# A change to a kernel

A Trainium2 kernel in raw Bass. Each change is traced through the code before it is run; then its result is given, and at the end why.

## The inputs

From the reference program:

~~~python
D_MODEL = 1024
BATCH = 1
SEQ = 256
DEPTH = 2
N_EVEN = (DEPTH + 1) // 2
N_ODD = DEPTH // 2
DIFF_HEADS = 4
DIFF_QK_DIM = 64
DIFF_V_DIM = 2 * DIFF_QK_DIM
ATTN_Q_BLOCK = 128
MOBA_HEADS = 4
MOBA_HEAD_DIM = 128
MOBA_BLOCK = 256
MOBA_TOPK = 3
MOBA_Q_CHUNK = 64
DIFF_QK_W = DIFF_HEADS * 2 * DIFF_QK_DIM
DIFF_V_W = DIFF_HEADS * DIFF_V_DIM
MOBA_W = MOBA_HEADS * MOBA_HEAD_DIM
HY_IN_W = 2 * DIFF_QK_W + DIFF_V_W + 3 * MOBA_W
HY_MIX_W = DIFF_V_W + MOBA_W
GLA_HEADS = 4
GLA_K_W = D_MODEL // 2
GLA_V_W = D_MODEL
GLA_DK = GLA_K_W // GLA_HEADS
GLA_DV = GLA_V_W // GLA_HEADS
GLA_GATE_RANK = 16
GLA_GATE_NORM = 16.0
GLA_CHUNK = 64
GLA_IN_W = 2 * GLA_K_W + 2 * GLA_V_W + GLA_GATE_RANK
D_FF = 4 * D_MODEL
ROPE_THETA = 10000.0
LN_EPS = 1e-5
RMS_EPS = 1e-5
DEEPNORM_ALPHA = (2 * DEPTH) ** 0.25
DEEPNORM_BETA = (8 * DEPTH) ** -0.25
N_MIXERS = 2
N_ATTN_LAYERS = (DEPTH + 1) // 2
N_POOL_LAYERS = DEPTH // 2
GRID_W = 64
EPS = 1e-6
HEAD_DIM = 64
N_KV_HEADS = 4
def setup_inputs(seed=0):
    out = dict(first_inputs(seed))
    for name, value in second_inputs(seed + 1).items():
        if name != "x":
            out[name + "_2"] = value
    return out
def setup_inputs(seed=0):
    import zlib
    import numpy as np
    out = dict(_drawn_inputs(seed))
    spreads = {}
    factors = {'diff_subln': 8.0,
     'gla_b_gate': 8.0,
     'gla_norm': 8.0,
     'attn_norm_2': 3.687,
     'attn_q_gain_2': 8.0,
     'attn_k_gain_2': 7.687,
     'xattn_norm_2': 7.551,
     'mem_norm_2': 5.282,
     'ffn_conv_b_2': 2.941}
    for name, (base, spread) in spreads.items():
        noise = np.random.default_rng([zlib.crc32(name.encode()), seed]).standard_normal(out[name].shape)
        drawn = base * np.exp(spread * noise) if base else spread * noise
        out[name] = jnp.asarray(drawn.astype(out[name].dtype))
    for name, factor in factors.items():
        out[name] = (out[name] * factor).astype(out[name].dtype)
    return out
~~~

## The kernel

This version passes the check below. Parts that the changes do not touch are left out, as marked.

~~~python
from contextlib import ExitStack
import numpy as np
import concourse.bass as bass
from concourse import mybir
from concourse.alu_op_type import AluOpType as ALU
ACT = mybir.ActivationFunctionType
AX = mybir.AxisListType.X
F32 = mybir.dt.float32
F32R = mybir.dt.float32r
BF16 = mybir.dt.bfloat16
U8 = mybir.dt.uint8
P = 128
D = 1024
T = 256
TT = T // P
# ... lines 16 to 30 left out
CH = 512
# ... lines 32 to 38 left out
C_IDENT = 0
# ... lines 40 to 45 left out
A_NAT = 0
# ... lines 47 to 50 left out
QK_SQ, QK_TMP, QK_P, QK_PT = 3072, 4096, 3072, 4096
# ... lines 52 to 60 left out
        self.s0, self.f0, self.r0 = Stage.slabs, Stage.frees, Stage.readies
# ... lines 62 to 67 left out
def plan():
    Stage.slabs = Stage.frees = Stage.readies = 0
    st = {}
# ... lines 71 to 95 left out
    for name, stage in st.items():
        if name in PREPS:
            stage.prep = PREPS.index(name)
    return st, Stage.slabs
# ... lines 100 to 106 stand in the diff
            "xattn_w_o", "ffn_w_up", "ffn_w_down"]
QK_HEADS = [(16, 4), (0, 8), (8, 8)]
def xn_count(name, t=TT - 1):
    return 2 * XNS.index(name) + t + 1
def x_count(name, t=TT - 1):
    return 2 * XS.index(name) + t + 1
def norm_count(name, t=TT - 1):
    return 2 * NORMS.index(name) + t + 1
def at(i, step, k):
    return k if i is None else i * step + k
def build(nc, d):
    st, S = plan()
    out = d["out"]
    with ExitStack() as ctx:
        def sb(name, shape, dt=F32):
            return ctx.enter_context(nc.sbuf_tensor(name, shape, dt))
        def sem(name):
            return ctx.enter_context(nc.semaphore(name))
# ... lines 125 to 129 left out
        X = sb("X", [P, TT, D])
        xn = sb("xn", [P, TT, D])
# ... lines 132 to 153 left out
        mx = sb("mx", [P, TT, 24])
        nb = sb("nb", [P, TT, 24])
        rs = sb("rs", [P, TT, 24])
        rr = sb("rr", [P, TT, 24])
        qsc = sb("qsc", [P, TT, 2, 16])
        pall = ctx.enter_context(nc.psum_tensor("ps", [P, 8, CH], F32))
        ps = [pall[:, i, :] for i in range(8)]
        xh, xl = xhl[:, :, 0, :], xhl[:, :, 1, :]
        ident = con[:, C_IDENT:C_IDENT + P]
# ... lines 163 to 169 left out
        def ar(col, *dims):
            n = int(np.prod(dims))
            v = arena[:, col:col + n]
            if len(dims) == 2:
                v = v.rearrange("p (a b) -> p a b", b=dims[1])
            elif len(dims) == 3:
                v = v.rearrange("p (a b c) -> p a b c", b=dims[1], c=dims[2])
            return v
# ... lines 178 to 192 left out
        def bank2(b):
            return ps[b].rearrange("p (a t) -> p a t", t=T)
        def bank4(b):
            return ps[b].rearrange("p (a t) -> p a t", t=P)
# ... lines 197 to 203 stand in the diff
            return v.rearrange("p h (n a s) -> p (h n) a s", a=2, s=s)
        raw_loaded = [sem(f"raw_loaded{i}") for i in range(LOWS)]
        wh_ready = sem("wh_ready")
        wl_ready = sem("wl_ready")
        slab_used = sem("slab_used")
        bank_free = sem("bank_free")
        bank_ready = sem("bank_ready")
        tr_done = sem("tr_done")
        xh_done = sem("xh_done")
# ... lines 213 to 233 left out
        xn_ready = sem("xn_ready")
# ... lines 235 to 242 left out
        scores_ready = sem("scores_ready")
        nb_ready = sem("nb_ready")
        exp_done = sem("exp_done")
        moba_free = sem("moba_free")
        diff_w = sem("diff_w")
        pT_ready = sem("pT_ready")
# ... lines 249 to 255 stand in the diff
        hid_sq = sem("hid_sq")
        hid_hi = sem("hid_hi")
        hid_lo = sem("hid_lo")
# ... lines 259 to 282 left out
        fill_done = sem("fill_done")
# ... lines 284 to 293 left out
        HY_PAIRS = []
        for t in range(TT):
            HY_PAIRS += [("diff", t, h) for h in range(4)] + [("moba", t, j) for j in range(2)]
        QK_PAIRS = [("gqa", t, j) for t in range(TT) for j in range(4)]
        XA_PAIRS = [("x", t, j) for j in range(2) for t in range(TT)]
        Q_HY, Q_QK = 0, len(HY_PAIRS)
        Q_XA = [Q_QK + len(QK_PAIRS), Q_QK + len(QK_PAIRS) + len(XA_PAIRS)]
        SCALE = {"diff": 64 ** -0.5, "moba": 128 ** -0.5, "gqa": 64 ** -0.5, "x": 256 ** -0.5}
        HY_FILLS = [(None, 0), (None, 2), ("diff", 0), ("diff", 2)] + [(None, b) for b in (8, 10, 12, 14)]
        QK_FILLS = [(None, b) for b in (8, 10, 0, 2, 4, 6)]
        def cols(kind, j):
            return {"diff": 2 * j, "moba": 8 + 2 * j, "gqa": 4 * j, "x": 2 * j}[kind]
        def key_pairs(kind, j):
            if j < 2:
                return qk[:, 4 + 2 * j:6 + 2 * j, :]
# ... lines 309 to 316 stand in the diff
            return bank2(slot)[:, :, 0:w]
        def gqa_pT(q):
            return qk[:, 12:16, :].rearrange("p a b -> p (a b)") if q % 2 else con[:, C_ROPE_D:C_ALL]
        def out_bank(kind, t, j):
            if kind == "diff":
# ... lines 322 to 329 stand in the diff
        def pbuf(kind):
            return {"diff": (HY_P, HY_PT), "moba": (HY_P, HY_PT), "gqa": (QK_P, QK_PT), "x": (XA_P, XA_PT)}[kind]
        GAINS = ["mem_norm0", "ln_mix_g0", "ln_mix_b0", "ln_ffn_g0", "ln_ffn_b0", "ln_mix_g1", "ln_mix_b1", "ln_ffn_g1", "ln_ffn_b1",
# ... lines 333 to 335 left out
        def _(sp):
# ... lines 337 to 349 left out
            for t in range(TT):
                sp.wait_ge(xn_ready, xn_count("final", t))
                sp.dma_start(out[0, t * P:(t + 1) * P, :], xn[:, t, :]).then_inc(out_done, 16)
            sp.wait_ge(out_done, 16 * TT)
        @block.gpsimd
        def _(pool):
# ... lines 356 to 359 left out
            def small(dst, src):
                nc.gpsimd.dma_start(dst, src).then_inc(small_loaded, 16)
            order = [0]
            def step(ins):
                order[0] += 1
                ins.then_inc(pool_order, 1)
                pool.wait_ge(pool_order, order[0])
            def norm(name, nh, scale, eps, ln=False, col=0):
                for t in range(TT):
                    pool.wait_ge(var_ready, norm_count(name, t))
                    dst = rmem[:, t:t + 1] if name == "mem" else rstd[:, t, col:col + nh]
                    src = mv[:, t, 1:2] if ln else var[:, t, col:col + nh]
# ... lines 372 to 389 left out
            for l in range(2):
                for a in range(4):
                    src = d["ffn_conv_w"][l, a] if a < 3 else d["ffn_conv_b"][l]
# ... lines 393 to 468 left out
        def _(act):
            order = [0]
            def step(ins):
                order[0] += 1
                ins.then_inc(act_order, 1)
                act.wait_ge(act_order, order[0])
# ... lines 475 to 481 left out
            def prep(name, base=0, ts=range(TT)):
                for t in ts:
                    for half in range(2):
                        act.wait_ge(tr_done, 4 * PREPS.index(name) + 2 * t + half + 1)
                        nc.scalar.activation(xh[:, 4 * half:4 * half + 4, t * P:(t + 1) * P], bank4(tr_bank(t, half, base, name)), ACT.Copy)\
                            .then_inc(xh_done, 1)
# ... lines 488 to 502 left out
            def rms_stats(src, w, v, ts=range(TT), junk=xn):
                for t in ts:
                    act.wait_ge(w, v(t))
                    nc.scalar.activation(junk[:, t, :], src[:, t, :], ACT.Square, accum_out=var[:, t, 0:1]).then_inc(var_ready, 1)
            def mem_prep(l):
                for t in range(TT):
                    for half in range(2):
                        act.wait_ge(mem_T, 4 * l + 2 * t + half + 1)
                        nc.scalar.activation(mT[:, 4 * half:4 * half + 4, 0, t * P:(t + 1) * P], bank4(4 + t + 2 * half), ACT.Copy).then_inc(mem_hi, 1)
            def fill_out(gap, k=0):
                i = FILL_GAPS.index(gap) + k
                l, kind, j = FILLS[i]
                act.wait_ge(slab_used, st["fill" + gap].s0 + k + 1)
                if i and i < 4:
                    act.wait_ge(kv_stored, 16 * i)
                dst = ar(XA_V, TT, D)[:, :, j * T:(j + 1) * T] if kind == "v" else xk[:, 2:4, :] if (l, j) == (1, 1) else kv_out
                nc.scalar.activation(dst, bank2(FILL_BANK[i]), ACT.Copy).then_inc(fill_done, 1)
                if i < 4:
                    act.wait_ge(fill_done, i + 1)
                    nc.scalar.dma_start(kv[i], kv_out.rearrange("p a t -> p (a t)")).then_inc(kv_stored, 16)
# ... lines 523 to 542 left out
            def softmax(pairs, q0, beside=None, before=None):
                def copy_pT(q):
                    kind, t, j = pairs[q - q0]
                    if kind != "diff":
                        return
                    w = width(kind, t)
                    act.wait_ge(pT_ready, q + 1)
                    if q >= 2:
                        act.wait_ge(pv_done, q - 1)
                    nc.scalar.activation(ar(HY_PT, 2, CH)[:, q % 2, 0:w], ps[ring(kind) + q % 2][:, 0:w], ACT.Copy).then_inc(wT_copied, 1)
                for q, (kind, t, j) in enumerate(pairs, q0):
                    w = width(kind, t)
                    pa, pt = pbuf(kind)
                    c = cols(kind, j)
# ... lines 557 to 568 stand in the diff
                    if q > q0:
                        copy_pT(q - 1)
                    if beside:
                        beside(q - q0)
            def ffn(name, base):
# ... lines 574 to 576 left out
                def group(g, i=None):
                    up = s0 + 2 * g - 1 if g else s0
                    act.wait_ge(slab_used, at(i, TURN, up + 1))
                    nc.scalar.activation(r[:, g % 2].rearrange("p (a t) -> p a t", t=T), halves(2 * (g % 2))[1], ACT.Copy).then_inc(up_low, 1)
                    act.wait_ge(hid_sq, at(i, TURN // 2, base + g + 1))
                    nc.scalar.activation(hh[:, g % 2, :, :].rearrange("p k t -> p (k t)"), h[:, g % 2, :], ACT.Copy).then_inc(hid_hi, 1)
# ... lines 583 to 597 left out
            def conv(name, l, base, cbase):
# ... lines 599 to 602 left out
                def mid(part, dst, ft, e, i):
                    act.wait_ge(bank_free, at(i, 8, stage.f0 + 4 + e + 1))
                    for a in range(2):
                        f = at(i, 8, ft + a)
                        ins = nc.scalar.activation(dst[:, a, :], u[:, part, a, :], ACT.Identity,
                                                   scale=cw[:, l, 1, bass.ds(f, 1)], bias=cw[:, l, 3, bass.ds(f, 1)])
                    ins.then_inc(conv_mid, 1)
                def group(g, i=None):
                    up = s0 + 3 * g - 1 if g else s0
                    act.wait_ge(slab_used, at(i, 12, up + 1))
                    if g:
                        act.wait_ge(conv_tap, at(i, 16, 2 * (cbase + 2 * g - 1)))
                    nc.scalar.activation(u[:, 0], halves(0)[1], ACT.Copy).then_inc(up_low, 1)
                    mid(0, cg[:, g % 2], 2 * g, 2 * g, i)
                    split(up + LOOKAHEAD, i, 12)
                    act.wait_ge(conv_tap, at(i, 16, 2 * (cbase + 2 * g + 1)))
                    nc.scalar.activation(sg[:, g % 2, :], cg[:, g % 2].rearrange("p a t -> p (a t)"), ACT.Silu).then_inc(gate_act, 1)
                    act.wait_ge(slab_used, at(i, 12, up + 2))
                    if g:
                        act.wait_ge(conv_tap, at(i, 16, 2 * (cbase + 2 * g)))
                    nc.scalar.activation(u[:, 1], halves(2)[1], ACT.Copy).then_inc(up_low, 1)
# ... lines 624 to 651 left out
            nat = ar(A_NAT, TT, 3072)
            def copy_nat(c):
                copy_a(g, (c, 2 * c), lambda t: nat[:, t, c * CH:(c + 1) * CH],
                       scale={0: SCALE["diff"], 2: SCALE["moba"]}.get(c, 1.0))
# ... lines 656 to 724 left out
            for t in range(TT):
# ... lines 726 to 728 left out
                if t == 0:
                    act.wait_ge(lv_ready, 17)
                    nc.scalar.activation(ar(GL_A01, 4, P), bank4(4), ACT.Copy).then_inc(a01_done, 1)
# ... lines 732 to 771 left out
            nat = ar(A_NAT, TT, 1536)
            for c, (h0, nh) in enumerate(QK_HEADS):
                splits(g, 2 * c, 2 * c + 2)
                copy_a(g, (c, 2 * c), lambda t: nat[:, t, QKV_COLS[c]:QKV_COLS[c] + CH], base=4)
                for t in range(TT):
                    e = 2 * c + t
                    act.wait_ge(bank_free, g.f0 + 4 + e + 1)
                    if e >= 2:
                        act.wait_ge(var_ready, norm_count("qk_k", 0) + e - 2)
                    nc.scalar.activation(ar(QK_SQ, 2, CH)[:, e % 2, 0:64 * nh], nat[:, t, 64 * h0:64 * (h0 + nh)], ACT.Square).then_inc(sq_done, 1)
                if c == 1:
                    blocks(8, QK_FILLS, 0, (0,))
            blocks(8, QK_FILLS, 0, (2,))
# ... lines 785 to 792 stand in the diff
            mem_prep(1)
            splits(st["wo"], 1, 2)
            rms_stats(X, x_ready, x_at("wo"), (0,))
            splits(st["wo"], 2, 3)
            rms_stats(X, x_ready, x_at("wo"), (1,))
            for l in range(2):
# ... lines 799 to 806 left out
                def exps_x(k):
                    _, t, j = XA_PAIRS[k]
                    q = Q_XA[l] + k
                    act.wait_ge(nb_ready, q + 1)
                    if k >= 2:
                        act.wait_ge(pT_ready, q - 1)
                    for u in range(2):
                        h = 2 * j + u
                        ins = nc.scalar.activation(ar(XA_P, 2, 2, T)[:, q % 2, u, :], bank2(k % 2)[:, u, :], ACT.Exp,
                                                   bias=nb[:, t, h:h + 1], accum_out=rs[:, t, h:h + 1])
                    ins.then_inc(exp_done, 1)
# ... lines 818 to 863 left out
        def _(dve):
            order = [0]
            def step(ins):
                order[0] += 1
                ins.then_inc(dve_order, 1)
            def sync():
                dve.wait_ge(dve_order, order[0])
# ... lines 871 to 879 left out
            def prep(name, base=0, ts=range(TT)):
                for t in ts:
                    for half in range(2):
                        dve.wait_ge(xh_done, 4 * PREPS.index(name) + 2 * t + half + 1)
                        part = slice(4 * half, 4 * half + 4), slice(t * P, (t + 1) * P)
                        nc.vector.tensor_tensor(xl[:, part[0], part[1]], bank4(tr_bank(t, half, base, name)), xh[:, part[0], part[1]].bitcast(F32),
                                                ALU.subtract).then_inc(bank_free, 1)
# ... lines 887 to 903 left out
            def mem_prep(l):
                for t in range(TT):
                    for half in range(2):
                        dve.wait_ge(mem_hi, 4 * l + 2 * t + half + 1)
                        part = slice(4 * half, 4 * half + 4), slice(t * P, (t + 1) * P)
                        nc.vector.tensor_tensor(mT[:, part[0], 1, part[1]], bank4(4 + t + 2 * half), mT[:, part[0], 0, part[1]].bitcast(F32),
                                                ALU.subtract).then_inc(mem_lo, 1)
# ... lines 911 to 937 left out
            def ln_ffn(l, f):
                w = wait_ffn(st[f"ffn{l}"].s0 + 2 * SQ_GROUPS, f)
                gg, bb = gain(f"ln_ffn_g{l}"), gain(f"ln_ffn_b{l}")
                for t in range(TT):
                    for c in range(2):
                        cs = slice(c * CH, (c + 1) * CH)
                        w(c, t)
                        step(nc.vector.scalar_tensor_tensor(X[:, t, cs], X[:, t, cs], ALPHA, ps[4 + 2 * c + t][:, :], ALU.mult, ALU.add,
                                                            accum_out=lnsum[:, t, c:c + 1]))
# ... lines 947 to 986 left out
            def rms_apply(name, gain_name, src=X, dst=xn, done=xn_ready, ts=range(TT)):
                gg = gain(gain_name)
                for t in ts:
                    dve.wait_ge(rstd_ready, norm_count(name, t))
                    nc.vector.scalar_tensor_tensor(dst[:, t, :], src[:, t, :], rstd[:, t, 0:1], gg, ALU.mult, ALU.mult).then_inc(done, 1)
# ... lines 992 to 1004 left out
            def softmax(pairs, q0, after, first=None):
                def post(q):
                    kind, t, j = pairs[q - q0]
                    w = width(kind, t)
                    if kind == "diff":
                        c = cols(kind, j)
                        p = ar(pbuf(kind)[0], 2, 2, T)[:, q % 2]
                        dve.wait_ge(exp_done, q + 1)
                        step(nc.vector.reciprocal(rr[:, t, c + 1:c + 2], rs[:, t, c + 1:c + 2]))
                        sync()
                        step(nc.vector.scalar_tensor_tensor(rr[:, t, c:c + 1], rs[:, t, c:c + 1], rr[:, t, c + 1:c + 2], lam[:, 2:3],
                                                            ALU.mult, ALU.mult))
                        sync()
                        nc.vector.scalar_tensor_tensor(p[:, 0, 0:w], p[:, 1, 0:w], rr[:, t, c:c + 1], p[:, 0, 0:w],
                                                       ALU.mult, ALU.add).then_inc(diff_w, 1)
                    else:
# ... lines 1021 to 1044 stand in the diff
                        post(q - 1)
                    if q >= q0 + 3:
                        after(q - q0 - 3)
                post(q0 + len(pairs) - 1)
                for k in range(len(pairs) - 3, len(pairs)):
                    after(k)
            def heads_out(dst, src, col, n, w, t):
                return nc.vector.tensor_tensor(dst.rearrange("p (h w) -> p h w", w=w), src.rearrange("p (h w) -> p h w", w=w),
                                               rr[:, t, col:col + n].unsqueeze(2).to_broadcast([P, n, w]), ALU.mult)
# ... lines 1054 to 1064 left out
            def ffn(name, base, lbase):
# ... lines 1066 to 1068 left out
                def group(g, i=None):
                    r2 = r[:, g % 2].rearrange("p (a t) -> p a t", t=T)
                    dve.wait_ge(up_low, at(i, TURN // 2, lbase + g + 1))
                    nc.vector.tensor_tensor(r2, halves(2 * (g % 2))[0], r2, ALU.add).then_inc(bank_free, 1)
                    dve.wait_ge(bank_free, at(i, TURN // 2, stage.f0 + 4 + g + 1))
                    nc.vector.scalar_tensor_tensor(h[:, g % 2, :], r[:, g % 2, :], 0.0, r[:, g % 2, :], ALU.max, ALU.mult).then_inc(hid_sq, 1)
                    dve.wait_ge(hid_hi, at(i, TURN // 2, base + g + 1))
# ... lines 1076 to 1092 left out
            def conv(name, l, base, cbase, lbase):
# ... lines 1094 to 1097 left out
                def sums(part, e, i):
                    dve.wait_ge(up_low, at(i, 8, lbase + e + 1))
# ... lines 1100 to 1149 left out
            nat = ar(A_NAT, TT, 3072)
# ... lines 1151 to 1206 left out
                step(nc.vector.tensor_tensor(dst, bank4(out_bank("diff", t, 0)), rstd[:, t, 0:4].unsqueeze(2).to_broadcast([P, 4, P]), ALU.mult))
# ... lines 1208 to 1305 left out
            nat = ar(A_NAT, TT, 1536)
            def head_sums(c, t):
                h0, nh = QK_HEADS[c]
                dve.wait_ge(sq_done, 2 * TT + 2 * c + t + 1)
                nc.vector.tensor_reduce(var[:, t, h0:h0 + nh], ar(QK_SQ, 2, CH)[:, t, 0:64 * nh].rearrange("p (h w) -> p h w", w=64),
                                        AX, ALU.add).then_inc(var_ready, 1)
# ... lines 1312 to 1342 left out
            for c in (1, 2):
# ... lines 1344 to 1347 left out
                for t in range(TT):
                    dve.wait_ge(bank_free, g.f0 + 4 + 2 * c + t + 1)
# ... lines 1350 to 1357 left out
            def query_scales(name, h0):
                for t in range(TT):
                    dve.wait_ge(rstd_ready, norm_count(name, t))
                    for a, scale in enumerate((SCALE["gqa"], -SCALE["gqa"])):
                        step(nc.vector.tensor_scalar(qsc[:, t, a, h0:h0 + 8], rstd[:, t, h0:h0 + 8], scale, None, ALU.mult))
                sync()
            def after_first():
                blocks(8, QK_FILLS, 4, (5,))
# ... lines 1366 to 1381 stand in the diff
            residual_rms(st["wo"], "xattn0", "xattn_norm0")
            for l in range(2):
                if l == 0:
                    prep("xq0")
                    splits(st["wo"], 3, 4)
# ... lines 1387 to 1389 left out
                def most_x(k):
                    _, t, j = XA_PAIRS[k]
                    dve.wait_ge(scores_ready, Q_XA[l] + k + 1)
                    nc.vector.tensor_reduce(nb[:, t, 2 * j:2 * j + 2], bank2(k % 2), AX, ALU.max, negate=True).then_inc(nb_ready, 1)
                def copy_x(k):
# ... lines 1395 to 1405 stand in the diff
                    if j == 1:
                        ins.then_inc(xn_ready, 1)
                for j in range(3):
# ... lines 1409 to 1431 left out
                else:
                    w = wait_a(st["xo1"])
# ... lines 1434 to 1472 left out
        def _(pe):
            def slab(s, i=None, step=0):
                pe.wait_ge(wl_ready, at(i, step, s + 1))
            def prep(src, w, v, base=0, warm=0, ts=range(TT), pairs=None):
                for t in ts:
                    if t and warm:
                        stay_warm(warm, 4)
                    pe.wait_ge(w, v(t))
                    for half in range(2):
                        for k in range(4):
                            c = (4 * half + k) * P
                            ins = nc.tensor.transpose(ps[tr_bank(t, half, base, pairs)][:, k * P:(k + 1) * P], src[:, t, c:c + P], ident)
                        ins.then_inc(tr_done, 1)
# ... lines 1486 to 1488 left out
            def chunk_a(stage, c, j, free=None, base=0, between=None, x=(xh, xl)):
                for half in range(2):
# ... lines 1491 to 1496 left out
                    for t, ks in ((0, (0, 1)), (1, (0, 1)), (0, (2, 3)), (1, (2, 3))) if s < 2 else [(t, range(4)) for t in range(TT)]:
                        if s < 2 and (t, ks[0]) == (0, 2):
                            slab(s)
                        if half == 0:
                            pe.wait_ge(bank_free, (stage.f0 if free is None else free) + 2 * c + t + 1)
                        if free is None and c == 0:
                            pe.wait_ge(bank_free, stage.f0 + (4 if half else 2 * t + 1))
# ... lines 1504 to 1509 left out
                            ins = nc.tensor.matmul(o, x[1][:, kt, ts], wa[:, k, :], start=False, stop=(kt == KT - 1))
                        if half == 1 and t == 0 and 3 in ks:
                            ins.then_inc(bank_ready, 1)
# ... lines 1513 to 1529 stand in the diff
                                pe.wait_ge(bank_free, stage.f0 + 2 * t + half + 1)
                            wa, wb = pair(s, CH)
                            o = ps[2 * c + t][:, :]
                            for k in range(4):
                                kt = 4 * half + k
                                nc.tensor.matmul(o, xh[:, kt, ts], wa[:, k, :], start=(kt == 0), stop=False)
                                nc.tensor.matmul(o, xh[:, kt, ts], wb[:, k, :], start=False, stop=False)
                                ins = nc.tensor.matmul(o, xl[:, kt, ts], wa[:, k, :], start=False, stop=(kt == KT - 1))
                            if t == 1:
                                ins.then_inc(slab_used, 1)
                        if t == 0:
                            ins.then_inc(bank_ready, 1)
            def mem_prep(l):
                pe.wait_ge(mem_normed, 2 * l + 2)
                for t in range(TT):
                    for half in range(2):
                        for k in range(4):
                            c = (4 * half + k) * P
                            ins = nc.tensor.transpose(ps[4 + t + 2 * half][:, k * P:(k + 1) * P], mem[l][:, t, c:c + P], ident)
                        ins.then_inc(mem_T, 1)
# ... lines 1550 to 1761 left out
            def scores(q, bank, kind, t, j):
                w = width(kind, t)
                if kind == "x":
                    pe.wait_ge(bank_free, st[f"xq{int(q >= Q_XA[1])}"].f0 + 4 + 2 * (j + 1))
                ts = slice(t * P, (t + 1) * P)
                both = score_bank(kind, bank, w)
                if kind in ("diff", "moba"):
                    nc.tensor.matmul(bank2(bank)[:, :, ts], identbf, maskbf.unsqueeze(1).to_broadcast([P, 2, P]), start=True, stop=False, skip_group_check=True)
                if kind == "diff":
                    ins = nc.tensor.matmul(both, qk[:, j, ts], key_pairs(kind, j)[:, :, 0:w], start=False, stop=True, skip_group_check=True)
                elif kind == "gqa":
                    for a in range(2):
                        for u in range(2):
                            hs = slice(64 * u, 64 * u + 64)
                            ins = nc.tensor.matmul(both[:, a, u, :], qk[hs, 2 * j + a, ts], qk[hs, 8 + j, :], start=True, stop=True)
                else:
                    for u in range(2):
                        o = bank2(bank)[:, u, 0:w]
                        if kind == "moba":
                            ins = nc.tensor.matmul(o, qk[:, 8 + 2 * j + u, ts], qk[:, 12 + 2 * j + u, 0:w], start=False, stop=True, skip_group_check=True)
                        else:
                            for k in range(2):
                                b = 2 * (2 * j + u) + k
                                kb = kv_out[:, b, :] if q >= Q_XA[1] and b < 2 else xk[:, b, :]
                                ins = nc.tensor.matmul(o, qk[:, b, ts], kb, start=(k == 0), stop=(k == 1))
                ins.then_inc(scores_ready, 1)
            ndiff = [0]
            copied = [0, 0]
            def probs_T(q, kind, t, j):
                w = width(kind, t)
                p = ar(pbuf(kind)[0], 2, 2, T)[:, q % 2]
                if kind == "diff":
                    ndiff[0] += 1
# ... lines 1795 to 1813 stand in the diff
                if kind == "moba" and t:
# ... lines 1815 to 1842 stand in the diff
                for k, pair in enumerate(pairs):
                    a = k + n - 1
                    if a < len(pairs):
# ... lines 1846 to 1856 stand in the diff
                return lambda t: x_count(name, t)
            def xn_at(name):
                return lambda t: xn_count(name, t)
# ... lines 1860 to 1875 left out
            nat = ar(A_NAT, TT, 3072)
# ... lines 1877 to 1880 left out
            def first_scores(half):
                if half == 0:
                    hy_blocks(range(4, 8))
                    pe.wait_ge(bank_free, st["hy_in"].f0 + 4 + 10)
# ... lines 1885 to 1888 left out
            pe.wait_ge(bank_free, st["hy_in"].f0 + 4 + 12)
# ... lines 1890 to 1902 left out
            pe.wait_ge(bank_free, g.f0 + 5)
            pe.wait_ge(fill_done, 2)
            for t in range(TT):
                nc.tensor.matmul(ps[4 + t][:, :], hlow[:, t * P:(t + 1) * P], wup, start=True, stop=True).then_inc(z_ready, 1)
            slab_wide(g.s0 + 2, 2)
            pe.wait_ge(bank_free, g.f0 + 6)
# ... lines 1909 to 1938 left out
            pe.wait_ge(bank_free, g.f0 + 8)
# ... lines 1940 to 1944 left out
            pe.wait_ge(bank_free, g.f0 + 4 + 5 + 8)
# ... lines 1946 to 1964 left out
            nat = ar(A_NAT, TT, 1536)
# ... lines 1966 to 1968 left out
            for c in range(3):
                if c == 2:
                    qk_blocks(range(2))
                pe.wait_ge(fill_done, 5 + min(c, 1))
                chunk_a(st["qkv"], c, 2 * c, base=4)
            pe.wait_ge(bank_free, st["qkv"].f0 + 4 + 4)
            fill("F")
            qk_blocks(range(2, 4))
            def first_quad():
                pe.wait_ge(blk_act, 4 + 2)
                pe.wait_ge(blk_dve, 4 + 1)
                scores(Q_QK, 0, *QK_PAIRS[0])
# ... lines 1981 to 1988 stand in the diff
                    fill("G", mid=lambda: prep(xn, xn_ready, xn_at("xattn0"), ts=(0,)))
                    prep(xn, xn_ready, xn_at("xattn0"), ts=(1,))
                def scores_x(k):
                    scores(Q_XA[l] + k, k % 2, *XA_PAIRS[k])
                def probs_x(k):
                    probs_T(Q_XA[l] + k, *XA_PAIRS[k])
# ... lines 1995 to 1998 left out
                if l == 0:
                    pe.wait_ge(kv_loaded, 16)
                    pe.wait_ge(fill_done, 9)
# ... lines 2002 to 2015 left out
                values_x(3, lambda: prep(xn, xn_ready, xn_at(f"x_heads{l}"), ts=(0,)))
                if l == 0:
                    project_out(st["xo0"], xn, xn_ready, xn_at("x_heads0"), first=False)
# ... lines 2019 to 2026 stand in the diff
                        keys(st["kv1"].s0 + j, j)
                    M = ar(PO_M, TT, 4 * T)
                    pe.wait_ge(pool_loaded, 32)
                    for t in range(TT):
                        pe.wait_ge(xn_ready, xn_count("pool", t))
# ... lines 2032 to 2039 left out
                    pe.wait_ge(bank_free, st["kv1"].f0 + 2)
# ... lines 2041 to 2052 left out
                    for c in range(2):
                        chunk_a(st["kv1"], c, 2 + 2 * c, free=st["kv1"].f0 - 2, base=4, x=(mT[:, :, 0, :], mT[:, :, 1, :]),
                                between=queries_T if c else None)
# ... lines 2056 to 2089 left out
def slabs(a):
    def cols(w, n0):
        return [w[:, n0:n0 + T].reshape(KT, P, T)]
    def chunk(w, n0):
        return [w[k:k + 4 * P, n0:n0 + CH].reshape(4, P, CH) for k in (0, 4 * P)]
# ... lines 2095 to 2106 left out
    def fills(gap):
        got = []
        for i, g in enumerate(FILL_GAPS):
            if g == gap:
# ... lines 2111 to 2116 stand in the diff
    for c in range(2):
        out += chunk(a["hy_w_out"], c * CH)
    out += fills("A")
# ... lines 2120 to 2127 left out
    for c in range(2):
        out += chunk(a["gla_w_out"], c * CH)
    out += fills("D")
    out += ffn(a["ffn_w1"][1], a["ffn_w2"][1])
    out += fills("E")
    for c in range(3):
# ... lines 2134 to 2140 stand in the diff
            for j in range(2, 4):
                out += cols(a["xattn_w_kv"][l], j * T)
            for c in range(2):
                out += chunk(a["xattn_w_kv"][l], D + c * CH)
# ... lines 2145 to 2166 left out
        for kind in ("mix", "ffn"):
# ... lines 2168 to 2183 left out
~~~

## The check

Each version is built for the chip and then run in the instruction-level simulator with its race detector on. The run must end, and the outputs must be finite and agree with the reference within bounds. A version can fail by a data race, a semaphore race, a deadlock, NaN or inf, wrong values, a read of memory that it has not written, or a refusal by the build. The simulator fills memory that was never written with NaN and refuses most reads of bytes that still belong to an earlier tile.

## Change 1, to the kernel above

~~~diff
--- before.py
+++ after.py
@@ -100,7 +100,7 @@
 NORMS = ["mem", "hy_heads", "ln_mix0", "ln_ffn0", "gla_heads", "ln_mix1", "ln_ffn1", "attn", "qk_k", "qk_q0", "qk_q1",
          "xattn0", "ffn0", "pool", "xattn1", "ffn1", "final"]
 PREPS = ["hy_in", "hy_out", "ffn0", "gla", "gla_out", "ffn1", "qkv", "wo", "xq0", "xo0", "conv0", "xq1", "xo1", "conv1"]
-XNS = ["hy_heads", "gla_heads", "attn", "qk_heads", "xattn0", "x_heads0", "ffn0", "pool", "xattn1", "x_heads1", "ffn1", "final"]
+XNS = ["hy_heads", "gla_heads", "attn", "xattn0", "x_heads0", "ffn0", "pool", "xattn1", "x_heads1", "ffn1", "final"]
 XS = ["mix0", "ffn0", "mix1", "ffn1", "wo", "xo0", "conv0", "pool", "xo1", "conv1"]
 QKV_COLS = [D, 0, CH]
 STREAMED = ["hy_w_in", "hy_w_out", "ffn_w1", "ffn_w2", "gla_w_in", "gla_w_out", "xattn_w_kv", "attn_w_qkv", "attn_w_o", "xattn_w_q",
@@ -197,7 +197,9 @@
         def halves(b):
             return [pall[:, b:b + 2, k * T:(k + 1) * T] for k in range(2)]
         def tr_bank(t, half, base=0, pairs=None):
-            return half if pairs in ("wo", "hy_out") and t == 0 else base + t + 2 * half
+            if pairs == "wo":
+                return 6 + half
+            return half if pairs == "hy_out" and t == 0 else base + t + 2 * half
         def pair(s, n):
             return [v.rearrange("p (k n) -> p k n", n=n) for v in (wh[:, s % RING, :], wl[:, s % LOWS, :])]
         def two(v, s):
@@ -249,7 +251,8 @@
         pT_copied = sem("pT_copied")
         wT_copied = sem("wT_copied")
         pv_done = sem("pv_done")
-        half_out = sem("half_out")
+        p_norm = sem("p_norm")
+        q_copied = sem("q_copied")
         sq_done = sem("sq_done")
         up_low = sem("up_low")
         q_low = sem("q_low")
@@ -309,8 +312,6 @@
             return xn[:, 1, :].rearrange("p (b t) -> p b t", t=T)[:, 2 * (j - 2):2 * (j - 2) + 2, :]
         def ring(kind):
             return 2 if kind in ("x", "gqa") else 3
-        def heads(kind):
-            return 4 if kind == "gqa" else 2
         def score_bank(kind, slot, w):
             if kind == "gqa":
                 return pall[:, 2 * slot:2 * slot + 2, :].rearrange("p u (j s) -> p j u s", s=T)
@@ -322,8 +323,6 @@
                 return 5 if t == 0 else 7
             if kind == "moba":
                 return 6
-            if kind == "gqa":
-                return 6 + j // 2
             return 4 + 2 * t + j
         def width(kind, t):
             return P * (t + 1) if kind in ("diff", "moba") else T
@@ -557,12 +556,10 @@
                     act.wait_ge(nb_ready, q + 1)
                     if q >= 2:
                         act.wait_ge(pT_ready, q - 1)
-                    for u in range(heads(kind)):
+                    for u in range(2):
                         sc = score_bank(kind, (q - q0) % ring(kind), w)
-                        ins = nc.scalar.activation(ar(pa, 2, heads(kind), T)[:, q % 2, u, 0:w], sc[:, u // 2, u % 2, :] if kind == "gqa" else sc[:, u, :], ACT.Exp,
-                                                   bias=nb[:, t, c + u:c + u + 1],
-                                                   scale=qsc[:, t, 0, c + u:c + u + 1] if kind == "gqa" else 1.0,
-                                                   accum_out=rs[:, t, c + u:c + u + 1])
+                        ins = nc.scalar.activation(ar(pa, 2, 2, T)[:, q % 2, u, 0:w], sc[:, u, :], ACT.Exp,
+                                                   bias=nb[:, t, c + u:c + u + 1], accum_out=rs[:, t, c + u:c + u + 1])
                     ins.then_inc(exp_done, 1)
                     if before:
                         before(q - q0)
@@ -785,8 +782,32 @@
             fill_out("F")
             splits(st["fillF"], 0, 1)
             blocks(8, QK_FILLS, 4, (4,))
-            softmax(QK_PAIRS, Q_QK, None, lambda k: fill_out("F", 1) if k == 0 else None)
-            prep("wo", ts=(0,))
+            def exps_q(k):
+                _, t, j = QK_PAIRS[k]
+                q = Q_QK + k
+                act.wait_ge(nb_ready, q + 1)
+                if k >= 2:
+                    act.wait_ge(pT_ready, q - 1)
+                sc = score_bank("gqa", k % 2, T)
+                for u in range(4):
+                    h = 4 * j + u
+                    ins = nc.scalar.activation(ar(QK_P, 2, 4, T)[:, k % 2, u, :], sc[:, u // 2, u % 2, :], ACT.Exp, bias=nb[:, t, h:h + 1],
+                                               scale=qsc[:, t, 0, h:h + 1], accum_out=rs[:, t, h:h + 1])
+                ins.then_inc(exp_done, 1)
+            def copy_q(k):
+                act.wait_ge(pT_ready, Q_QK + k + 1)
+                if k >= 2:
+                    act.wait_ge(tr_done, 4 * PREPS.index("wo") + k // 2)
+                nc.scalar.activation(gqa_pT(k), pall[:, 4:6, :].rearrange("p b s -> p (b s)"), ACT.Copy).then_inc(q_copied, 1)
+            for k in range(len(QK_PAIRS)):
+                exps_q(k)
+                if k == 0:
+                    fill_out("F", 1)
+                else:
+                    copy_q(k - 1)
+                if k == 4:
+                    prep("wo", ts=(0,))
+            copy_q(len(QK_PAIRS) - 1)
             splits(st["fillF"], 1, 2)
             splits(st["wo"], 0, 1)
             prep("wo", ts=(1,))
@@ -1021,24 +1042,13 @@
                         dve.wait_ge(pT_ready, q + 1)
                         if q >= 2:
                             dve.wait_ge(pv_done, q - 1)
-                        if kind == "gqa":
-                            ins = nc.vector.tensor_copy(gqa_pT(q), pall[:, 4:6, :].rearrange("p b s -> p (b s)"))
-                        else:
-                            ins = nc.vector.tensor_copy(ar(pbuf(kind)[1], 2, CH)[:, q % 2, 0:2 * w], ps[ring(kind) + q % 2][:, 0:2 * w])
-                        ins.then_inc(pT_copied, 1)
+                        nc.vector.tensor_copy(ar(pbuf(kind)[1], 2, CH)[:, q % 2, 0:2 * w], ps[ring(kind) + q % 2][:, 0:2 * w]).then_inc(pT_copied, 1)
                 for q, (kind, t, j) in enumerate(pairs, q0):
                     w = width(kind, t)
                     c = cols(kind, j)
                     dve.wait_ge(scores_ready, q + 1)
                     sc = score_bank(kind, (q - q0) % ring(kind), w)
-                    if kind == "gqa":
-                        most = mx[:, t, c:c + 4]
-                        step(nc.vector.tensor_reduce(most.rearrange("p (j u) -> p j u", u=2), sc, AX, ALU.max))
-                        sync()
-                        ins = nc.vector.tensor_tensor(nb[:, t, c:c + 4], most, qsc[:, t, 1, c:c + 4], ALU.mult)
-                    else:
-                        ins = nc.vector.tensor_reduce(nb[:, t, c:c + 2], sc, AX, ALU.max, negate=True)
-                    ins.then_inc(nb_ready, 1)
+                    nc.vector.tensor_reduce(nb[:, t, c:c + 2], sc, AX, ALU.max, negate=True).then_inc(nb_ready, 1)
                     if first and q == q0:
                         first()
                     if q > q0:
@@ -1366,16 +1376,31 @@
                 query_scales("qk_q1", 8)
             query_scales("qk_q0", 0)
             splits(st["fillF"], 0, 1)
-            def qk_heads(t, c):
-                dve.wait_ge(pv_done, Q_QK + 4 * t + 2 * c + 2)
-                step(nc.vector.reciprocal(rr[:, t, 8 * c:8 * c + 8], rs[:, t, 8 * c:8 * c + 8]))
+            def most_q(k):
+                _, t, j = QK_PAIRS[k]
+                dve.wait_ge(scores_ready, Q_QK + k + 1)
+                most = mx[:, t, 4 * j:4 * j + 4]
+                step(nc.vector.tensor_reduce(most.rearrange("p (j u) -> p j u", u=2), score_bank("gqa", k % 2, T), AX, ALU.max))
                 sync()
-                heads_out(xn[:, t, c * CH:(c + 1) * CH], ps[out_bank("gqa", t, 2 * c)][:, :], 8 * c, 8, 64, t).then_inc(xn_ready if c else half_out, 1)
-            softmax(QK_PAIRS, Q_QK, lambda k: qk_heads(k // 4, k % 4 // 2) if k in (1, 3, 5) else None, after_first)
-            prep("wo", ts=(0,))
+                nc.vector.tensor_tensor(nb[:, t, 4 * j:4 * j + 4], most, qsc[:, t, 1, 4 * j:4 * j + 4], ALU.mult).then_inc(nb_ready, 1)
+            def norm_q(k):
+                _, t, j = QK_PAIRS[k]
+                p = ar(QK_P, 2, 4, T)[:, k % 2]
+                dve.wait_ge(exp_done, Q_QK + k + 1)
+                step(nc.vector.reciprocal(rr[:, t, 4 * j:4 * j + 4], rs[:, t, 4 * j:4 * j + 4]))
+                sync()
+                nc.vector.tensor_tensor(p, p, rr[:, t, 4 * j:4 * j + 4].unsqueeze(2).to_broadcast([P, 4, T]), ALU.mult).then_inc(p_norm, 1)
+            for k in range(len(QK_PAIRS)):
+                most_q(k)
+                if k == 0:
+                    after_first()
+                else:
+                    norm_q(k - 1)
+                if k == 5:
+                    prep("wo", ts=(0,))
+            norm_q(len(QK_PAIRS) - 1)
             splits(st["fillF"], 1, 2)
             splits(st["wo"], 0, 1)
-            qk_heads(1, 1)
             mem_apply(1)
             prep("wo", ts=(1,))
             mem_prep(1)
@@ -1395,11 +1420,11 @@
                     q = Q_XA[l] + k
                     dve.wait_ge(pT_ready, q + 1)
                     if k >= 2:
-                        dve.wait_ge(pv_done, q - 1)
+                        dve.wait_ge(pv_done, q - 1 - len(QK_PAIRS))
                     nc.vector.tensor_copy(ar(XA_PT, 2, CH)[:, q % 2, :], ps[2 + q % 2][:, :]).then_inc(pT_copied, 1)
                 def xa_after(t, j):
                     k = XA_PAIRS.index(("x", t, j))
-                    dve.wait_ge(pv_done, Q_XA[l] + k + 1)
+                    dve.wait_ge(pv_done, Q_XA[l] + k + 1 - len(QK_PAIRS))
                     step(nc.vector.reciprocal(rr[:, t, 2 * j:2 * j + 2], rs[:, t, 2 * j:2 * j + 2]))
                     sync()
                     ins = heads_out(xn[:, t, j * CH:(j + 1) * CH], ps[4 + 2 * t + j][:, :], 2 * j, 2, T, t)
@@ -1513,17 +1538,17 @@
                     ins.then_inc(slab_used, 1)
                     if between:
                         between(half)
-            def project_out(stage, src, w, v, between=None, first=True, at_c=0):
+            def project_out(stage, src, w, v, between=None, first=True):
                 if first:
                     prep(src, w, v, ts=(0,))
                 for t in range(TT):
                     ts = slice(t * P, (t + 1) * P)
                     for c in range(2):
                         for half in range(2):
-                            if (t, c, half) == (0, 1, 1):
+                            if src is not None and (t, c, half) == (0, 1, 1):
                                 prep(src, w, v, ts=(1,))
-                            if between and (t, c, half) == (1, at_c, 1):
-                                between()
+                            if between:
+                                between((t, c, half))
                             s = stage.s0 + 2 * c + half
                             slab(s)
                             if c == 0:
@@ -1795,19 +1820,15 @@
                     pe.wait_ge(diff_w, ndiff[0])
                 else:
                     pe.wait_ge(exp_done, q + 1)
-                if kind == "gqa":
-                    p = ar(QK_P, 2, 4, T)[:, q % 2]
-                    if q > Q_QK:
-                        pe.wait_ge(pT_copied, len(HY_PAIRS) - 8 + q - Q_QK)
-                for u in range(1 if kind == "diff" else heads(kind)):
+                for u in range(1 if kind == "diff" else 2):
                     for k in range(w // P):
                         c = u * w + k * P
-                        o = ps[4 + c // CH][:, c % CH:c % CH + P] if kind == "gqa" else ps[ring(kind) + q % 2][:, c:c + P]
+                        o = ps[ring(kind) + q % 2][:, c:c + P]
                         ins = nc.tensor.transpose(o, p[:, u, k * P:(k + 1) * P], ident)
                 ins.then_inc(pT_ready, 1)
             def values(q, kind, t, j, v, mid=None):
                 w = width(kind, t)
-                pT = gqa_pT(q) if kind == "gqa" else ar(pbuf(kind)[1], 2, CH)[:, q % 2]
+                pT = ar(pbuf(kind)[1], 2, CH)[:, q % 2]
                 copied[kind == "diff"] += 1
                 pe.wait_ge(wT_copied if kind == "diff" else pT_copied, copied[kind == "diff"])
                 n = w // P
@@ -1815,28 +1836,44 @@
                     pe.wait_ge(moba_free, 1)
                 if kind == "x" and j == 0:
                     pe.wait_ge(bank_free, st[f"xq{int(q >= Q_XA[1])}"].f0 + 4 + 3 + t)
-                if kind == "gqa" and t and j == 0:
-                    pe.wait_ge(half_out, 1)
-                if kind == "gqa" and t and j == 2:
-                    pe.wait_ge(xn_ready, xn_count("qk_heads", 0))
                 bank = ps[out_bank(kind, t, j)]
-                for u in range(1 if kind == "diff" else heads(kind)):
-                    h = j if kind == "diff" else heads(kind) * j + u
+                for u in range(1 if kind == "diff" else 2):
+                    h = j if kind == "diff" else 2 * j + u
                     if mid and u == 1:
                         mid()
                     if kind == "diff":
                         o, vc, vw = bank[:, j * P:(j + 1) * P], 2048 + j * P, P
                     elif kind == "moba":
                         o, vc, vw = bank[:, h * P:(h + 1) * P], 2560 + h * P, P
-                    elif kind == "gqa":
-                        o, vc, vw = bank[:, (h % 8) * 64:(h % 8 + 1) * 64], 1280 + (h // 4) * 64, 64
                     else:
                         o, vc, vw = bank[:, u * T:(u + 1) * T], h * T, T
                     for k in range(n):
                         c = u * w + k * P
                         ins = nc.tensor.matmul(o, pT[:, c:c + P], v[:, k, vc:vc + vw], start=(k == 0), stop=(k == n - 1))
                 ins.then_inc(pv_done, 1)
-            def attention(pairs, q0, v, started=0, before_last=None, in_last=None, first_values=None):
+            def probs_q(k):
+                pe.wait_ge(p_norm, k + 1)
+                if k:
+                    pe.wait_ge(q_copied, k)
+                p = ar(QK_P, 2, 4, T)[:, k % 2]
+                for u in range(4):
+                    for b in range(TT):
+                        c = u * T + b * P
+                        ins = nc.tensor.transpose(ps[4 + c // CH][:, c % CH:c % CH + P], p[:, u, b * P:(b + 1) * P], ident)
+                ins.then_inc(pT_ready, 1)
+            def values_q(k, v):
+                _, t, j = QK_PAIRS[k]
+                pe.wait_ge(q_copied, k + 2)
+                if t:
+                    pe.wait_ge(bank_free, st["wo"].f0 + 1 + j // 2)
+                for b in range(TT):
+                    for a in range(2):
+                        pT = gqa_pT(k + a).rearrange("p (u b s) -> p u b s", b=TT, s=P)[:, :, b, :]
+                        o = ps[6 + j // 2][64 * a:64 * a + 64, :].rearrange("p (u s) -> p u s", s=P)
+                        vc = 1280 + (j + a) * 64
+                        ins = nc.tensor.matmul(o, v[:, b, vc:vc + 64], pT, start=(b == 0), stop=(b == TT - 1))
+                ins.then_inc(tr_done, 1)
+            def attention(pairs, q0, v, started=0, before_last=None, in_last=None):
                 n = ring(pairs[0][0])
                 for k in range(started, n - 1):
                     scores(q0 + k, k, *pairs[k])
@@ -1846,11 +1883,8 @@
                         scores(q0 + a, a % n, *pairs[a])
                     if before_last and k == len(pairs) - 1:
                         before_last()
-                    if k == 1 and first_values:
-                        first_values()
-                        values(q0, *pairs[0], v)
                     probs_T(q0 + k, *pair)
-                    if k > (1 if first_values else 0):
+                    if k:
                         values(q0 + k - 1, *pairs[k - 1], v)
                 values(q0 + len(pairs) - 1, *pairs[-1], v, in_last)
             def x_at(name):
@@ -1981,8 +2015,35 @@
                 qk_blocks(range(4, 6), bank=4)
             fill("F", 1, mid=first_quad)
             blocks_done(8, QK_FILLS)
-            attention(QK_PAIRS, Q_QK, nat, started=1, first_values=lambda: pe.wait_ge(fill_done, 8), before_last=lambda: prep(xn, xn_ready, xn_at("qk_heads"), ts=(0,), pairs="wo"))
-            project_out(st["wo"], xn, xn_ready, xn_at("qk_heads"), lambda: mem_prep(1), first=False)
+            def scores_q(k):
+                scores(Q_QK + k, k % 2, *QK_PAIRS[k])
+            scores_q(1)
+            probs_q(0)
+            scores_q(2)
+            probs_q(1)
+            scores_q(3)
+            pe.wait_ge(fill_done, 8)
+            values_q(0, nat)
+            probs_q(2)
+            scores_q(4)
+            probs_q(3)
+            scores_q(5)
+            values_q(2, nat)
+            probs_q(4)
+            scores_q(6)
+            probs_q(5)
+            scores_q(7)
+            values_q(4, nat)
+            probs_q(6)
+            def last_pairs(at):
+                if at == (0, 0, 1):
+                    probs_q(7)
+                if at == (0, 1, 0):
+                    values_q(6, nat)
+                if at == (1, 0, 1):
+                    pe.wait_ge(bank_free, st["wo"].f0 + 4)
+                    mem_prep(1)
+            project_out(st["wo"], None, None, None, last_pairs, first=False)
             for l in range(2):
                 g = st[f"xq{l}"]
                 if l == 0:
@@ -2019,8 +2080,8 @@
                     fill("H", mid=lambda: prep(xn, xn_ready, xn_at("ffn0"), ts=(0,)))
                     prep(xn, xn_ready, xn_at("ffn0"), ts=(1,))
                 else:
-                    project_out(st["xo1"], xn, xn_ready, xn_at("x_heads1"), first=False, at_c=1,
-                                between=lambda: prep(xn, xn_ready, xn_at("ffn1"), base=4, ts=(0,)))
+                    project_out(st["xo1"], xn, xn_ready, xn_at("x_heads1"), first=False,
+                                between=lambda at: prep(xn, xn_ready, xn_at("ffn1"), base=4, ts=(0,)) if at == (1, 1, 1) else None)
                 conv(f"conv{l}", 2 * SQ_GROUPS + CV_GROUPS * l)
                 if l == 0:
                     for j in range(2):
@@ -2111,6 +2172,7 @@
                 l, kind, j = FILLS[i]
                 got += cols(a["xattn_w_kv"][l], (D if kind == "v" else 0) + j * T)
         return got
+    paired = a["attn_w_o"].reshape(2, 2, 4, 64, D).transpose(0, 2, 1, 3, 4).reshape(D, D)
     out = []
     for n0 in (0, 512, 1536, 2048, 1024, 2560):
         out += chunk(a["hy_w_in"], n0)
@@ -2134,7 +2196,7 @@
         out += chunk(a["attn_w_qkv"], QKV_COLS[c])
     out += fills("F")
     for c in range(2):
-        out += chunk(a["attn_w_o"], c * CH)
+        out += chunk(paired, c * CH)
     out += fills("G")
     for l in range(2):
         if l:
~~~

### Trace

1. The diff, hunk by hunk.
 - `XNS` loses `"qk_heads"`, so later `xn_count` values drop by 2.
 - `tr_bank` for `"wo"` becomes `6 + half`.
 - `half_out` goes; `p_norm` and `q_copied` come.
 - `heads` and the gqa arm of `out_bank` go.
 - The ACT gqa softmax becomes `exps_q` and `copy_q` (banks 0-5, `QK_P`, `gqa_pT`), with `prep("wo", ts=(0,))` at k == 4.
 - The DVE gqa softmax becomes `most_q` and `norm_q`, with prep at k == 5. `qk_heads` goes.
 - The x waits on `pv_done` drop by `len(QK_PAIRS)` = 8.
 - `project_out` calls `between` at every step.
 - PE gets `probs_q`, `values_q` and `last_pairs`, and `values_q` increments `tr_done`.
 - The host permutes the rows of `attn_w_o`.

2. Values layout. `probs_q` places head u, key block b at column `u * T + b * P` of banks 4 and 5. `copy_q` copies all 1024 columns flat, and `rearrange("p (u b s) -> p u b s")[:, :, b, :]` gives [128, 4, 128]. The stationary operand is `v[:, b, vc:vc + 64]`, K=128 and M=64, so the output is 64 rows by 512 columns, one bank. Row 64a+d, column (u, s) holds head 4(j+a)+u. The old `vc` was `1280 + (h // 4) * 64` = 1280+64j for pair j; the new one is 1280+64(j+a), which agrees.

3. Does the projection weight match? Bank 6+half goes to `xh[:, 4 * half:4 * half + 4]`, so k-tile 4·half+u holds rows (a, d) of head 8·half+4a+u. The host reshape is (half, a, u, 64), and transpose(0,2,1,3,4) gives (half, u, a, 64). These are equal. Normalisation moves onto p per query row: `norm_q` multiplies p by `rr` broadcast over keys before the transpose, so the result is the same.

4. Accumulation in one bank. Order for bank 6: (b0,a0) start, (b0,a1) start, (b1,a0), (b1,a1). Does a1's start clear a0's bits? The PSUM page of the Trainium skill says a first matmul clears the bank only on the 32-partition quadrants it writes, and that groups in different quadrants are independent. a0 covers quadrants 0-1 and a1 covers 2-3, so no bits are lost. Both have K=128, so they are different column tiles, not row tiles. Output start 64 is a permitted column tile. Whether a group check tracks partitions cannot be read here; it stays a small risk.

5. `tr_done`. "wo" is index 7, base 28. `values_q(0,2,4,6)` bring it to 29, 30, 31, 32, exactly what prep awaits for (t, half) = (0,0), (0,1), (1,0), (1,1). "xq0" starts at 32. Only PE increments it.

6. pT buffers. `copy_q(2)` and `copy_q(3)` wait for 29 (`values_q(0)` done reading both buffers), 4 and 5 for 30, 6 and 7 for 31. `values_q(k)` waits `q_copied` k+2. `probs_q(k)` waits `q_copied` k before overwriting banks 4 and 5. Parity of `gqa_pT(k)` equals that of 12+k. The even buffer overwrites rope columns of `con`. `copy_q(0)` follows `probs_q(0)`, hence `p_norm` 1, hence DVE past `after_first`. PE passed `blocks_done` as well.

7. p buffers and score banks. `exps_q(k)` waits `pT_ready` q-1, so `probs_q(k-2)` has read the slot. `norm_q(k)` waits `exp_done`, and `probs_q` waits `p_norm` k+1. `scores_q(2)` follows `probs_q(0)`, whose `p_norm` implies exp 0 and max 0 are finished with banks 0 and 1. Middle trip: `scores_q(5)` follows `probs_q(3)`, slot 1. Last: `scores_q(7)` follows `probs_q(5)`. All are closed.

8. Banks 6 and 7. `values_q(0)` waits `fill_done` 8. `values_q(4)` waits `bank_free` f0+1 and `values_q(6)` waits f0+2, incremented by the DVE subtract that reads bank 6 or 7 after ACT's copy. `mem_prep(1)` writes banks 4 to 7 after `bank_free` f0+4, and after `values_q(6)` awaited the eighth copy.

9. Circular wait in the loops? ACT runs exps4, copy3, prep t0; that prep needs `values_q(2)`, which needs copies 0-3 and scores 5 issued, all available. DVE at k=5 runs most5, norm4, prep. PE reaches `scores_q(5)` before `values_q(2)`, so no cycle. `probs_q(5)` needs norm5 in DVE trip 6, which needs `scores_q(6)`, issued earlier. `values_q(4)` needs copy5 in ACT trip 6, after exps6, which needs most6 and `probs_q(4)`. `probs_q(6)` needs norm6 in trip 7 after most7; `scores_q(7)` is already issued.

10. The tail. PE begins (0,0,0) on bank 0, whose pair 6 is finished because `probs_q(6)` waited `p_norm` 7. At (0,0,1) `probs_q(7)` waits `p_norm` 8, so banks 2 and 3 are free before (0,1,0). Bank 1 was shared only by pair 6. `values_q(6)` at (0,1,0) needs copy7, which needs `probs_q(7)` and 31: both are earlier on PE.

11. Slabs. ACT's `splits(st["fillF"], 1, 2)` now sits after `copy_q(7)`, which waits for PE inside `project_out`. Is a slab needed before then? The value of `LOOKAHEAD` is left out. In the kernel before the change, (0,1,1) needed slab s0+3 while ACT's `splits(st["wo"], 1, 2)` followed `mem_prep(1)`, which PE reached at (1,0,1). Hence s0+3 must come from `splits(wo, 0, 1)` or earlier, a lookahead of at least 3. With that, s0 and s0+1 are split by `splits(fillF, 0, 1)` or before; s0+2 and s0+3 come after copy7 and are required only after `values_q(6)` is issued. No cycle.

12. Prep t1. (1,0,0) waits f0+3. ACT prep t1 waits 31 and 32, both supplied by then. DVE does the splits, `mem_apply(1)`, then prep t1. `mem_prep(1)` at (1,0,1) still precedes the ACT wait's follower `splits(wo, 1, 2)`.

13. Other counters. `pT_copied` loses 8 increments, and `copied[0]` counts only moba and x values, so they agree. `pv_done` is 12 before x; for k=2, `q - 1 - 8` = 13, meaning the first x value is done. `xn_ready` loses the two qk_heads increments with the list entry. `pT_ready`, `exp_done`, `nb_ready`, `scores_ready` and `bank_free` keep their totals. The other use of `between`, for xo1, tests (1,1,1), as before.

14. Earlier writes. DVE `mem_apply(1)` used to follow all values through `qk_heads(1, 1)`; now it may precede `values_q(6)`. The storage of `mem[1]` is in lines left out, so an alias with `nat` or `QK_P` cannot be judged. `xh`/`xl` for t0 are written earlier, at k == 4 on ACT and k == 5 on DVE; their last printed users are the qkv chunks, which PE issues before `values_q(0)`, whose `tr_done` the prep awaits. `xn` now has no reader in this phase, so the `rms_stats` junk write is freer than before.

15. Operands. ACT reads two adjacent PSUM banks, which the VectorE copy did before. `norm_q` is VectorE in SBUF with a [P,4,256] broadcast. No GpSimd instruction touches PSUM. All are legal.

16. No printed line yields a failure. The riskiest new access is `values_q` writing bank 6 or 7 again for t = 1, closed by `pe.wait_ge(bank_free, st["wo"].f0 + 1 + j // 2)`. The remaining doubts are the unseen placement of `mem[1]` and the group check. The forecast is a pass.

Verdict before the run: it passes the check (chance of passing: 77 in 100).

### Result

The version passed the check.

## Why change 1 passed

A near version failed with a data race:

~~~text
PsumBankConflict: PSUM bank conflict (core 0): PE WRITE(ps) and the earlier Activation READ(ps) both use PSUM bank 7, partitions 0-31, and nothing orders them: the earlier instruction is Activation instruction #387 and engine PE is only synchronized with Activation instructions through #386.
Prior Instruction I-1572 : ACT Activation wait:S[tr_done]>=32 out=[dt.float32r@xhl_set+2176:[[4096, 128], [512, 4], [1, 128]]] in=[dt.float32@ps_set+3584:[[4096, 128], [1, 512]], 0, 1, 0] func=ActivationFunctionType.Copy  update:S[xh_done]++1
[cut]
~~~

From that version to this one:

~~~diff
--- before.py
+++ after.py
@@ -2042,4 +2042,5 @@
                     values_q(6, nat)
                 if at == (1, 0, 1):
+                    pe.wait_ge(bank_free, st["wo"].f0 + 4)
                     mem_prep(1)
             project_out(st["wo"], None, None, None, last_pairs, first=False)
~~~

The easiest place to break is the end of `last_pairs`. Through `return 6 + half` the change makes both "wo" preps read banks 6 and 7, which `values_q` now fills with already transposed outputs. `mem_prep(1)` writes `ps[4 + t + 2 * half]`, that is banks 4 to 7. Before the change `prep("wo", ts=(1,))` read banks 1 and 3, so the two did not meet.

`between` runs before the stage's own wait at that step. When `at == (1, 0, 1)`, PE has waited only for `stage.f0 + 3`, from step (1, 0, 0). That covers the half in bank 6. The half in bank 7 is covered by `pe.wait_ge(bank_free, st["wo"].f0 + 4)`: the fourth increment comes from the DVE subtract, which itself waits for `xh_done` of the ACT copy.

The near version lacks exactly this line. Its message names Activation #387, waiting `S[tr_done]>=32` and reading `ps_set+3584`, which is 7 times 512, bank 7; PE was synchronized only through #386. The PE instruction is not printed; it is likely a `mem_prep(1)` transpose into bank 7. The rule, no unordered accesses by two engines to one bank and quadrant, is in the message, and the PSUM page of the Trainium skill states the collision per bank and quadrant.

The trace in hindsight. The forecast was right. Step 8 decided it: it places `mem_prep(1)` after `bank_free` f0+4 and says the increment follows ACT's copy. It gave this one sentence and did not note that the stage's own wait comes after `between`; step 16 ranked the `values_q` wait as riskier.

Step 10 is false in "Bank 1 was shared only by pair 6": slot 0 is banks 0 and 1, used by pairs 0, 2, 4 and 6.

Step 11 rested on a bound for `LOOKAHEAD` inferred from the kernel before the change, and on left-out split code. Step 14 left the place of `mem[1]` open, and step 4 the group check. The pass settles, for build and simulator, that no deadlock, reported race or refusal arises there; it settles nothing about a chip.

To carry over. When transposes move to other PSUM banks, list every later writer of those banks. For a callback placed ahead of its stage's wait, count which `bank_free` value has really been awaited when it runs.
